# A change to a kernel

A Trainium2 kernel in raw Bass. Each change is traced through the code before it is run; then its result is given, and at the end why.

## The inputs

From the reference program:

~~~python
D_MODEL = 1024
BATCH = 1
SEQ = 256
DEPTH = 2
HEAD_DIM = 64
ROPE_THETA = 10000.0
A_Q_HEADS = 8
A_KV_HEADS = 2
A_WINDOW = 128
A_BLOCK = 128
B_Q_HEADS = 8
B_Q_RANK = 256
B_IDX_HEADS = 8
B_IDX_DIM = HEAD_DIM
B_TOPK_MAX = 256
B_QBLOCK = 128
C_HEADS = 16
C_BLOCK = 256
C_TOPK = 3
C_QCHUNK = 16
D_FF = 4 * D_MODEL
N_EVEN = (DEPTH + 1) // 2
N_ODD = DEPTH // 2
DN_ALPHA = (2 * DEPTH) ** 0.25
DN_BETA = (8 * DEPTH) ** -0.25
LN_EPS = 1e-5
RMS_EPS = 1e-6
AB_WIDTHS = (A_Q_HEADS * HEAD_DIM, A_KV_HEADS * HEAD_DIM, A_KV_HEADS * HEAD_DIM,
             B_Q_RANK, HEAD_DIM, HEAD_DIM, B_IDX_DIM, B_IDX_HEADS)
AB_IN_WIDTH = sum(AB_WIDTHS)
AB_MIX_WIDTH = (A_Q_HEADS + B_Q_HEADS) * HEAD_DIM
C_WIDTH = C_HEADS * HEAD_DIM
N_A_LAYERS = DEPTH // 2
N_B_LAYERS = DEPTH - N_A_LAYERS
HGRN_EXPAND = 128
HGRN_HEADS = D_MODEL // HGRN_EXPAND
HGRN_DK = HGRN_EXPAND
HGRN_DV = D_MODEL // HGRN_HEADS
HGRN_CHUNK = 64
MLA_HEADS = 16
MLA_NOPE = 128
MLA_ROPE = 64
MLA_V = 128
def setup_inputs(seed=0):
    out = dict(first_inputs(seed))
    for name, value in second_inputs(seed + 1).items():
        if name != "x":
            out[name + "_2"] = value
    return out
def setup_inputs(seed=0):
    import zlib
    import numpy as np
    out = dict(_drawn_inputs(seed))
    spreads = {}
    factors = {'ab_q_norm': 8.0,
     'ab_sinks': 6.295,
     'hgrn_norm_2': 3.351,
     'hgrn_g_norm_2': 4.693,
     'mla_norm_2': 8.0,
     'mla_q_norm_2': 8.0,
     'kv_in_norm_2': 8.0,
     'kv_norm_2': 8.0,
     'final_norm_2': 8.807,
     'mlp_norm_2': 4.258}
    for name, (base, spread) in spreads.items():
        noise = np.random.default_rng([zlib.crc32(name.encode()), seed]).standard_normal(out[name].shape)
        drawn = base * np.exp(spread * noise) if base else spread * noise
        out[name] = __import__('jax').numpy.asarray(drawn.astype(out[name].dtype))
    for name, factor in factors.items():
        out[name] = (out[name] * factor).astype(out[name].dtype)
    return out
~~~

## The kernel

This version passes the check below. Parts that the changes do not touch are left out, as marked.

~~~python
import math
import concourse.bass as bass
from concourse import mybir
from contextlib import ExitStack
D = 1024
SEQ = 256
P = 128
TT = SEQ // P
KT = D // P
HD = 64
D_FF = 4 * D
HEADS_A, KV_A, HEADS_B, HEADS_C = 8, 2, 8, 16
TOPK = min(256, SEQ // 4)
IDX_HEADS = 8
HG_HEADS = 8
# ... lines 16 to 22 left out
SLOTS = 4
AB = 0
# ... lines 25 to 39 left out
NCOLS = _at
# ... lines 41 to 49 left out
    for _ in range(n - 1):
# ... lines 51 to 55 left out
HTF = 0
ADAW = HTF + 2048
ADAC = ADAW + 3 * D
GATE = ADAC + 3 * D
SCR = GATE + D
ARENA = SCR + 7424
SUMS = (2, 2, 3, 2)
START_BUFS = 8
def START_BUF(A, i):
    at = (ADAW, ADAW + D, SCR, SCR + D, SCR + 2 * D, SCR + 3 * D, SCR + 4 * D, SCR + 5 * D)[i % START_BUFS]
    return A[:, at:at + D]
def two_block_kernel(nc, stream, ada_w, ada_b, x, x_t, pos, cols, ln_g, ln_b, sinks, g_norm, final_norm,
# ... lines 68 to 73 left out
    with ctx:
        def sb(name, shape, dt=f32):
            return ctx.enter_context(nc.sbuf_tensor(name, shape, dt))
        def sem(name):
            return ctx.enter_context(nc.semaphore(name))
# ... lines 79 to 85 left out
        A = sb("A", [P, ARENA])
        ident = sb("ident", [P, P])
        perm = sb("perm", [P, P])
        ones = sb("ones", [P, P])
# ... lines 90 to 92 left out
        cosT = sb("cosT", [P, SEQ])
        sinT = sb("sinT", [P, SEQ])
        vec = sb("vec", [P, NCOLS])
        silu_c = sb("silu_c", [P, KT])
        zero8 = sb("zero8", [P, KT])
        sc_c = sb("sc_c", [P, KT])
        bi_c = sb("bi_c", [P, KT])
        tmp_c = sb("tmp_c", [P, 4, KT])
# ... lines 101 to 112 left out
        banks = ctx.enter_context(nc.psum_tensor("banks", [P, 8, 512], f32))
        B = [banks[:, i, :] for i in range(8)]
        level_ps = [banks[:, i:i + 2, :].rearrange("p b c -> p (b c)") for i in (4, 6)]
        def arena(at, *shape):
            n = 1
            for s in shape:
                n *= s
            v = A[:, at:at + n]
            if len(shape) == 2:
                v = v.rearrange("p (a b) -> p a b", a=shape[0])
            return v
        def two(v):
            return v.rearrange("p (a b) -> p a b", a=2)
        hTf = arena(HTF, KT, SEQ)
        cT_f = arena(HTF + 1024, 2, SEQ)
        ada_acc, gate_r = arena(ADAC, 3 * D), arena(GATE, D)
# ... lines 129 to 134 stand in the diff
        def ada_part(part):
            return arena(ADAW + D * part, D)
        def adas_before(s_, k=0, part=0):
            return KT * (0, 2, 4, 7)[s_] + SUMS[s_] * k + part
        late_w = [arena(SCR + 5120 + D * i, D) for i in range(2)]
        N = arena(SCR, TT, D)
        rows = arena(SCR + 2048, 2, D)
        u_f = arena(SCR + 4096, 2, 512)
# ... lines 143 to 145 left out
        AB_QK = SCR
        AB_TOK = SCR + 16 * 256
        AB_CQ = AB_TOK + 512
        AB_IX = AB_CQ
        AB_TMP = AB_IX + 768
        TURNED = HTF + 1536
# ... lines 152 to 154 left out
        C_V, C_QK = SCR, SCR + 2048
        C_TMP = C_QK + 4096
        H_Q, H_K, H_F, H_V, H_G, H_ST = 0, 2048, 4096, 6144, 8192, 10240
# ... lines 158 to 176 left out
        raw_full = [sem(f"raw_full{i}") for i in range(SLOTS)]
        ld_start = [sem(f"ld_start{i}") for i in range(START_BUFS)]
        (hi_done, lo_done, unit_done, fill_done, fill_read, u_ready, v_step, y_done, y_read, rstd_ready,
         n_ready, pair_turned, pair_f, pair_ready, x_ready) = map(sem, (
            "hi_done", "lo_done", "unit_done", "fill_done", "fill_read", "u_ready", "v_step", "y_done", "y_read",
            "rstd_ready", "n_ready", "pair_turned", "pair_f", "pair_ready", "x_ready"))
        ld_xt = [sem(f"ld_xt{i}") for i in range(2)]
# ... lines 184 to 195 stand in the diff
         out_ready, stored, duo_scores, duo_max, duo_exp, duo_diag, duo_turned, duo_probs, duo_out, duo_hi, duo_ready) = map(sem, (
            "ix_ps", "ix_relu", "ix_used", "chosen", "e_done", "silu_done", "lb_in", "lb_exp", "lv_ps", "lv_used", "s01_done",
            "ho_ps", "ho_sq", "ho_read", "sq_done", "half_ready", "staged", "o_ready", "out_ready", "stored", "duo_scores", "duo_max",
# ... lines 199 to 201 left out
        def duo(g):
            buf = [A[:, HTF + 768 * (g % 2) + 384 * e:][:, 0:384] for e in range(2)]
# ... lines 204 to 224 left out
        STAGE = {"hg": (HTF, HTF + 512), "la": (TURNED, TURNED), "lb": (HTF, HTF + 512)}
# ... lines 226 to 228 left out
        def fills(u, form, src, reader, dsts):
            return [("fill", u, i, len(dsts), form, src, reader, d) for i, d in enumerate(dsts)]
        LAG, DUO_LAG = 3, 2
        def whole(s_, k):
            return [("ada", s_, k, part) for part in range(SUMS[s_])]
        def turn_pair(name, j):
            return [("turn", name, j)]
        def rest(u):
            return [("rest", u)]
        def downs(u0, groups, after=None):
            s, n_ = [], len(groups)
            for j, g in enumerate(groups):
                if j < n_ - 2:
                    s += [("down", u0 + j, g, j == 0)] + (after or {}).get(j, []) + rest(u0 + j + SLOTS)
            return s + [("last", u0 + n_ - 2, groups[-2:])]
        def ab_steps():
# ... lines 245 to 266 stand in the diff
                if i < TOPK // 16:
# ... lines 268 to 278 stand in the diff
                taken, parts[:] = parts[:n_], parts[n_:]
                return taken
            s = []
            for j in range(4):
                s += fills(CU + j, "N", "h", "plain", [arena(C_V, TT, D)[:, :, 256 * j:256 * j + 256]])
# ... lines 284 to 289 left out
            rope = lambda j: [("rope", C_TMP, TURNED, C_QK + 512 * j, 512)]
# ... lines 291 to 294 left out
                s += (score(c) + exps(c) if c >= 0 else []) + fills(u, "T", "h", "rope", [C_TMP]) + rest(u - 1 + SLOTS)
# ... lines 296 to 375 left out
        block = ctx.enter_context(nc.Block())
        @block.sync
        def _(sp):
            def load(u, s):
                sp.dma_start(raw[:, s, :], stream[u]).then_inc(raw_full[s], 16)
            def load_start(i):
                if i >= START_BUFS:
                    sp.wait_ge(ada_used, i - START_BUFS + 1)
                part, k = i // KT, i % KT
                sp.dma_start(START_BUF(A, i), ada_w[0, k, :, D * part:D * part + D]).then_inc(ld_start[i % START_BUFS], 16)
# ... lines 386 to 400 stand in the diff
            sp.wait_ge(bias_col, 1)
            sp.wait_ge(consts_ready, 2)
            for (k0, k1), buf in gate_bufs[:-1]:
                sp.dma_start(buf.rearrange("p (k n) -> p k n", n=D),
                             ada_w[0, k0:k1, :, 2 * D:3 * D].rearrange("k p n -> p k n")).then_inc(ld_gate, 16)
            for u in (6, 7):
                sp.wait_ge(lo_done, u + 1 - SLOTS)
                load(u, u - SLOTS)
            with sp.Fori(2, UNITS // SLOTS) as i:
                for s in range(SLOTS):
                    sp.wait_ge(lo_done, SLOTS * i + (s + 1 - SLOTS))
                    load(SLOTS * i + s, s)
            for u in range(UNITS // SLOTS * SLOTS, UNITS):
                sp.wait_ge(lo_done, u + 1 - SLOTS)
                load(u, u % SLOTS)
            for t in range(TT):
# ... lines 417 to 426 stand in the diff
            held = {}
            ready = {}
            made = {}
            led = set()
            def claim(b):
                if b in held:
                    pe.wait_ge(*held[b])
# ... lines 434 to 443 left out
            def fill(u, part, parts, form, src, reader):
# ... lines 445 to 449 left out
                if u not in led:
# ... lines 451 to 462 left out
                    else:
                        for a in range(1 if form == "Th" else 2):
                            o = bank[:, 256 * a:256 * a + 256]
                            for k in range(kts):
# ... lines 467 to 470 left out
                                if form == "N":
                                    at = P * a
                                    last = mm3(o, hh[:, k, at:at + P], hl[:, k, at:at + P], wh[:, k, 0:256],
                                               wl[:, k, 0:256], k == 0, k == kts - 1)
                                else:
                                    at = 256 * part + P * a
# ... lines 477 to 484 left out
            def lead(units):
                for t in range(TT):
                    if t == 1:
                        groups(1)
                    for i, u in enumerate(units):
# ... lines 490 to 494 left out
                        for k in range(KT):
                            if i == 0 and k % 4 == 0:
                                pe.wait_ge(pair_ready, n["pair"] - 1 + k // 4)
                            at = P * t
# ... lines 499 to 584 left out
            def duo_pv(g):
# ... lines 586 to 591 left out
                for t in range(TT):
                    for e in range(2):
                        m = pe.matmul(B[3][64 * e:64 * e + 64, P * t:256], d["v"][e][t],
                                      d["p"][e][:, 0:256] if t == 0 else d["p"][e][:, 256:384], start=t == 0, stop=t == 1,
                                      skip_group_check=True)
# ... lines 597 to 610 left out
            def qk(k):
# ... lines 612 to 615 left out
                for t in range(TT):
# ... lines 617 to 620 left out
                    m = pe.matmul(bank[:, 256 * t:256 * t + P], ident_b[:, :], causal_b[:, :], start=False, stop=True,
                                  skip_group_check=True)
# ... lines 623 to 630 left out
            def pv(k):
# ... lines 632 to 638 left out
                pe.matmul(B[7][:, P:2 * P], pt[:, 2 * P:3 * P], h["v"][1], start=False, stop=True,
                          skip_group_check=True).then_inc(pv_done, 1)
            def mlp(m, u0, s_gate):
# ... lines 642 to 671 left out
                pe.wait_ge(gate_read, n["gates"])
# ... lines 673 to 683 left out
                if s_gate:
# ... lines 685 to 687 left out
                    mm.then_inc(gate_ps, 1)
                    n["gates"] += 1
                    held[3] = (gate_read, n["gates"])
                weights(D_unit(u0, k))
                pe.wait_ge(u_ready, PAIRS * m + k)
                down_last(D_unit(u0, k - 1), [(u_hi[j], u_lo[j]) for j in ((k - 1) % 2, k % 2)],
                          lambda: pe.wait_ge(u_ready, PAIRS * m + k + 1))
                n["fill"] += PAIRS
# ... lines 696 to 708 stand in the diff
            pe.wait_ge(consts_ready, 1)
            for step in STEPS:
                kind, a = step[0], step[1:]
# ... lines 712 to 733 stand in the diff
                    fill(*a[0:6])
                elif kind == "rope":
                    pe.wait_ge(turn_f, n["turn"] + 1)
                    claim(2)
# ... lines 738 to 741 left out
                elif kind == "turn2":
                    n["c"] += 1
                    pe.wait_ge(consts_ready, 2)
# ... lines 745 to 751 left out
                elif kind == "index":
                    h = a[0]
                    if h == 0:
                        pe.wait_ge(*ready[(AB + 3, 0)])
                        pe.wait_ge(*ready[(AB + 4, 1)])
                        pe.wait_ge(gate_read, n["gates"])
# ... lines 758 to 766 left out
                elif kind == "duo":
                    g, first, last = a
                    if g == first:
                        pe.wait_ge(gate_read, n["gates"])
# ... lines 771 to 782 left out
                elif kind == "score":
                    if a[0] == 8:
                        pe.wait_ge(gate_read, n["gates"])
# ... lines 786 to 808 left out
                elif kind in ("down", "last"):
                    u, g = a[0], a[1]
                    if kind == "down" and a[2]:
                        if n["y"]:
                            pe.wait_ge(y_read, n["y"])
                        pe.wait_ge(gate_read, n["gates"])
# ... lines 815 to 832 left out
                elif kind == "bound":
                    b, what, _, _, second, units = a
# ... lines 835 to 895 left out
        def _(act):
            n = dict(fill=0, rope=0, pair=0, rstd=0, e=0, x=0, part=0, gates=0)
            def hi(u, s, k):
# ... lines 899 to 901 left out
                act.activation(w_hi[:, s, :], raw[:, s, :], ACT.Copy).then_inc(hi_done, 1)
# ... lines 903 to 938 left out
            def duo_copies(g):
                for e in range(2):
                    act.wait_ge(duo_turned, 2 * g + e + 1)
                    act.activation(duo(g)["p"][e], B[6 + e][:, 0:384], ACT.Copy).then_inc(duo_probs, 1)
            def duo_high(g):
                act.wait_ge(duo_out, g + 1)
                act.activation(duo(g)["to"][0], B[3][:, 0:256], ACT.Copy).then_inc(duo_hi, 1)
            def load_ada(s, k, part, i=0):
                act.wait_ge(ada_used, adas_before(s, k - 1, part + 1) if isinstance(i, int) else
                            3 * i + adas_before(s, k - 1, part + 1))
                src = ada_w[s, k + i] if isinstance(i, int) else ada_w[s, i + k]
                act.dma_start(ada_part(part), src[:, D * part:D * part + D]).then_inc(ld_adas[part], 16)
            def load_late(s, k, used, i=0):
                act.wait_ge(late_used, used)
                src = ada_w[s, k] if isinstance(i, int) else ada_w[s, i + k]
# ... lines 954 to 963 stand in the diff
                    act.dma_start(ada_part(part), ada_w[s, 0, :, D * part:D * part + D]).then_inc(ld_adas[part], 16)
            def mlp(m, u0, s_ada, s_gate):
# ... lines 966 to 978 left out
                if s_gate:
                    act.wait_ge(late_zero, m + 1)
                    act.dma_start(gate_r[0:1, :], ada_b[s_gate:s_gate + 1, 2 * D:3 * D]).then_inc(late_bias, 16)
# ... lines 982 to 993 left out
                for k in (PAIRS - 2, PAIRS - 1):
                    relu(k, k % 2, T_unit(u0, k))
                    ahead(T_unit(u0, k))
                    if k < PAIRS - 1:
                        ahead(D_unit(u0, k - 1))
                        if s_ada:
                            for part in range(SUMS[s_ada]):
                                load_ada(s_ada, KT - 1, part)
# ... lines 1002 to 1007 stand in the diff
                for h in range(2):
                    ins = act.activation(gate_r[:, 512 * h:512 * h + 512], B[b + h][:, :], ACT.Identity, bias=ones[:, 0:1])
                ins.then_inc(gate_read, 1)
                n["gates"] += 1
            act.dma_start(start_bias, ada_b[0:1, 0:2 * D]).then_inc(ld_bias, 16)
            act.wait_ge(ld_vec, 16)
            act.activation(silu_c[:, :], vec[:, 0:KT], ACT.Exp, scale=-1.0).then_inc(c_exp, 1)
# ... lines 1015 to 1024 stand in the diff
                        for k in (2 * j, 2 * j + 1):
                            ins = act.activation(hTf[:, k, :], hTf[:, k, :], ACT.Identity, scale=sc_c[:, k:k + 1],
                                                 bias=bi_c[:, k:k + 1])
                        ins.then_inc(pair_f, 1)
# ... lines 1029 to 1051 stand in the diff
                    u, part, parts, form, src, reader, dst = a
                    if part == parts - 1:
                        act.wait_ge(unit_done, u + 1)
# ... lines 1055 to 1059 left out
                    if u == ML + 5 and part == 0:
                        act.wait_ge(roped, n["rope"])
                    if reader == "plain":
                        if len(dst.shape) == 3:
                            act.activation(dst, two(bank[:, :]), ACT.Copy).then_inc(fill_read, 1)
                        else:
                            act.activation(dst, bank[:, :], ACT.Copy).then_inc(fill_read, 1)
                    elif reader == "rope":
# ... lines 1068 to 1071 left out
                        act.activation(A[:, dst + 512 * (r % 2):][:, 0:w], bank[:, 0:w], ACT.Copy).then_inc(turn_f, 1)
# ... lines 1073 to 1108 left out
                elif kind == "duo":
                    g, first, last = a
# ... lines 1111 to 1129 left out
                elif kind == "head":
# ... lines 1131 to 1142 left out
                    if 0 <= k - 2 < MLA_HEADS:
# ... lines 1144 to 1146 left out
                        act.activation(head(k - 2)["pp"][1], B[6][:, 0:384], ACT.Copy).then_inc(pt_done, 1)
                elif kind == "turn":
# ... lines 1149 to 1156 left out
                    at = STAGE[name][j % 2]
# ... lines 1158 to 1173 left out
                elif kind == "bound":
                    b, what, last_unit, scales, second, _ = a
# ... lines 1176 to 1202 left out
                    for t in range(TT):
# ... lines 1204 to 1208 left out
                        if what != "final":
                            if t == 0 and b < 3:
                                act.wait_ge(col_ready, b + 2)
# ... lines 1212 to 1222 left out
                elif kind == "hg_start":
# ... lines 1224 to 1226 left out
                    act.dma_start(cosT[:, :], rope_2[:, 0, :]).then_inc(ld_rope2, 16)
                    act.dma_start(sinT[:, :], rope_2[:, 1, :]).then_inc(ld_rope2, 16)
                    act.wait_ge(lb_in, 1)
                    act.activation(tmp_c[:, 2, :], tmp_c[:, 0, :], ACT.Exp)
                    act.activation(tmp_c[:, 3, :], tmp_c[:, 1, :], ACT.Exp).then_inc(lb_exp, 1)
                elif kind == "level" and a[0] == LEVELS:
                    for g in range(2):
                        act.wait_ge(lv_ps, 2 * LEVELS + g + 1)
                        act.activation(A[:, H_S01 + 512 * g:H_S01 + 512 * g + 512], B[6 + g][:, :],
                                       ACT.Copy).then_inc(s01_done, 1)
# ... lines 1237 to 1246 left out
                elif kind == "turn_tile":
                    t = a[0]
                    for j in range(2):
                        n["pair"] += 1
                        act.wait_ge(pair_turned, n["pair"] - 4)
                        act.activation(hTf[:, 4 * j:4 * j + 4, P * t:P * t + P],
                                       B[2 * t + j][:, :].rearrange("p (k s) -> p k s", k=4), ACT.Copy).then_inc(pair_f, 1)
        @block.vector
        def _(v):
            n = dict(step=0, plain=0, rope=0, pair=0, e=0, row=0, n=0, gates=0, x=0, y=0, sq=0, root=0, half=0, f=0, staged=0, u={})
            def link(ins):
                n["step"] += 1
                ins.then_inc(v_step, 1)
                v.wait_ge(v_step, n["step"])
# ... lines 1261 to 1306 left out
            def split_tile(t, hi, lo):
                for j in range(2):
                    c = slice(4 * j, 4 * j + 4)
                    split(hTf[:, c, P * t:P * t + P], hi[:, c, P * t:P * t + P], lo[:, c, P * t:P * t + P])
            def low(u, s):
                v.wait_ge(hi_done, u + 1)
# ... lines 1313 to 1329 stand in the diff
                    v.wait_ge(ada_used, adas_before(s, k - 1, part + 1))
                v.scalar_tensor_tensor(out=ada_acc[:, c], in0=ada_part(part), scalar=silu_c[:, k:k + 1], in1=ada_acc[:, c],
                                       op0=ALU.mult, op1=ALU.add).then_inc(ada_used, 1)
            def mlp(m, u0, s_ada, s_gate):
                p0, st = n["plain"], n["step"]
                def late(k, used, i=0):
                    at = k if isinstance(i, int) else 0
                    col = silu_c[:, k:k + 1] if isinstance(i, int) else silu_c[:, bass.ds(i + k, 1)]
                    loads = 16 * (7 * m + 1) if at == 0 else 16 * (m + 1)
                    v.wait_ge(ld_late[at], loads if isinstance(i, int) else 16 * i + (loads + 16))
                    v.wait_ge(late_used, used)
                    v.scalar_tensor_tensor(out=gate_r, in0=late_w[at], scalar=col, in1=gate_r,
                                           op0=ALU.mult, op1=ALU.add).then_inc(late_used, 1)
# ... lines 1343 to 1353 left out
                if s_gate:
                    v.memset(gate_r, 0.0).then_inc(late_zero, 1)
                square(0, 0, st, None)
                square(1, 1, st + 2, None)
                if s_ada:
                    zero_acc()
                    v.wait_ge(ld_bias, 16 * (s_ada + 1))
# ... lines 1361 to 1366 left out
                if m >= 2:
                    n["step"] = st + 4
                    for t in range(TT):
# ... lines 1370 to 1372 left out
                        link(v.tensor_scalar(ve[:, t:t + 1], ve[:, t:t + 1], 1.0 / D, RMS_EPS, ALU.mult, ALU.add))
                        link(v.reciprocal(nmr[:, t:t + 1], ve[:, t:t + 1]))
                    st = n["step"] - 4
                with v.Fori(0, LOOPS) as i:
                    for j in range(2):
                        square(2 * i + (2 + j), j, 4 * i + (st + 4 + 2 * j), 4 * i + D_unit(u0, j))
                        low_ahead(T_unit(u0, 2 + j), i)
# ... lines 1380 to 1386 stand in the diff
                                                       op0=ALU.mult, op1=ALU.add).then_inc(ada_used, 1)
                        low_ahead(D_unit(u0, 1 + j), i)
                        if s_gate and j == 1:
# ... lines 1390 to 1402 left out
            def duo_maxima(g):
                b, at = 2 * (g % 2), duo(g)["bank"]
# ... lines 1405 to 1428 left out
            def zero_acc():
                v.memset(ada_acc, 0.0).then_inc(acc_zero, 1)
            v.memset(zero8[:, :], 0.0)
            v.memset(ones[:, :], 1.0).then_inc(consts_ready, 1)
# ... lines 1433 to 1442 stand in the diff
                link(v.tensor_copy(cs, ang.bitcast(mybir.dt.int32)))
                link(v.tensor_scalar(ang, cs, rc[:, 0:1], None, ALU.mult))
                for i, quarter in enumerate((0.0, 0.25)):
                    r = arena(ANGLES + SEQ * (2 + i), SEQ)
                    link(v.tensor_scalar(cs, ang, 1.0 / TWO_PI, quarter, ALU.mult, ALU.add))
                    link(v.tensor_scalar(cs, cs, ROUNDER, None, ALU.add))
                    link(v.tensor_scalar(cs, cs, ROUNDER, None, ALU.subtract))
                    link(v.tensor_copy(r, ang))
                    for part in TWO_PI_PARTS:
                        link(v.scalar_tensor_tensor(out=r, in0=cs, scalar=-part, in1=r, op0=ALU.mult, op1=ALU.add))
                    if quarter:
                        link(v.tensor_scalar(r, r, TWO_PI / 4, None, ALU.add))
                    link(v.tensor_scalar(r, r, PI_BELOW, -PI_BELOW, ALU.min, ALU.max))
                v.wait_ge(ld_sink, 16)
                mark(v.tensor_scalar(sink_n, sink_r[:, :], -1.0, None, ALU.mult))
                r = arena(ANGLES + 2 * SEQ, SEQ)
                v.tensor_scalar(r, r, rc[:, 1:2], None, ALU.mult).then_inc(ang_ready, 1)
# ... lines 1460 to 1485 stand in the diff
                                       (3, band_b[:, P:2 * P]), (2, band_b[:, 2 * P:3 * P])):
                            ins = v.tensor_copy(dst[:, :], cst[:, i, :])
# ... lines 1488 to 1501 stand in the diff
                        zero_acc()
                elif kind == "fill":
                    u, part, parts, form, src, reader, dst = a
# ... lines 1505 to 1507 left out
                    if reader in ("silu", "forget", "gate"):
# ... lines 1509 to 1523 left out
                        else:
# ... lines 1525 to 1529 left out
                            v.tensor_scalar(k, f, -1.0, 1.0, ALU.mult, ALU.add).then_inc(silu_done, 1)
                elif kind == "rope":
                    tmp, turned_at, dst, w = a
                    r = n["rope"]
                    n["rope"] += 1
                    v.wait_ge(turn_f, r + 1)
                    v.wait_ge(trig_done, 1)
                    if w == 256:
                        v.wait_ge(ld_rope2, 32)
                    def shape(x_):
                        return two(x_) if w == 512 else x_
                    cos, sin = ((cosT[:, :].unsqueeze(1).to_broadcast([P, 2, SEQ]),
# ... lines 1542 to 1547 stand in the diff
                    v.wait_ge(turn_ps, r + 1)
                    link(v.tensor_tensor(shape(tb), shape(B[2][:, 0:w]), sin, ALU.mult))
                    v.tensor_tensor(d, d, tb, ALU.add).then_inc(roped, 1)
                elif kind == "ada":
                    ada(a[0], a[1], a[2])
# ... lines 1553 to 1605 left out
                elif kind == "duo":
                    g, first, last = a
# ... lines 1608 to 1637 left out
                elif kind == "turn":
                    name, j = a
                    at, c = STAGE[name][j % 2], slice(2 * j, 2 * j + 2)
                    split(two(A[:, at:at + 512]), *(t_[:, c, :] for t_ in TURN_TO[name]))
                elif kind == "bound":
                    b, what, last_unit, _, second, lead = a
                    if b == 0:
                        v.wait_ge(ld_x, 16)
                    if b < 4:
                        v.wait_ge(gate_read, b + 1)
# ... lines 1648 to 1834 left out
                elif kind == "hg_out":
                    t = a[0]
                    o = A[:, H_F:H_F + 2048].rearrange("p (h t v) -> p h t v", h=HG_HEADS, t=TT)[:, :, t, :]
                    gate = arena(H_G, TT, D)[:, t, :].rearrange("p (h v) -> p h v", h=HG_HEADS)
# ... lines 1839 to 1937 left out
~~~

## The check

Each version is built for the chip and then run in the instruction-level simulator with its race detector on. The run must end, and the outputs must be finite and agree with the reference within bounds. A version can fail by a data race, a semaphore race, a deadlock, NaN or inf, wrong values, a read of memory that it has not written, or a refusal by the build. The simulator fills memory that was never written with NaN and refuses most reads of bytes that still belong to an earlier tile. The race detector takes semaphore waits and drains, with what follows from them, as order. Queue order serves between TensorE's matmuls and transposes, except in the row-tile case below; on another engine it does not order a compute instruction's write after an earlier compute instruction's read, whatever the distance. It also counts as data races, when nothing orders them, two engines on one PSUM bank and 32-partition quadrant, reads included; two matmuls from different row tiles of one tiling mode into one bank and quadrant; and two Pool instructions in which different Q7 cores both read or both write the same 16 partitions, the cores being counted from each operand's start partition. A wait on an engine's compute instruction covers its earlier compute instructions. Most reads of SBUF or PSUM bytes last written under another tensor's name are refused, padding included.

## Change 1, to the kernel above

~~~diff
--- before.py
+++ after.py
@@ -129,6 +129,10 @@
         ANGLES = SCR + 6 * D
         START_CONSTS = ADAW + 2 * D
         start_bias = X[0:1, :, :].rearrange("p t d -> p (t d)")
+        mod_rows = {0: arena(ADAC, 512), "gate": arena(ADAC + 512, 512), 1: arena(HTF + 1536, 512)}
+        row_bank = {0: 4, "gate": 5, 1: 2}
+        next_bias = arena(ADAC + D, 2 * D)[0:1, :]
+        row_w = [[arena(ADAW, D), arena(ADAW + D, D)], [arena(ADAW + 2 * D, D), arena(ADAC, D)]]
         gate_bufs = [((0, 2), X[:, :, :].rearrange("p t d -> p (t d)")), ((2, 5), arena(ADAW, 3 * D)),
                      ((5, 7), arena(SCR + 2 * D, 2 * D)), ((7, 8), arena(HTF, D))]
         gate_w = [buf[:, D * i:D * i + D] for (k0, k1), buf in gate_bufs for i in range(k1 - k0)]
@@ -184,12 +188,14 @@
         ld_late = [sem(f"ld_late{i}") for i in range(2)]
         late_used, late_bias, late_zero = map(sem, ("late_used", "late_bias", "late_zero"))
         ld_adas = [sem(f"ld_ada{i}") for i in range(3)]
+        ld_rows = [[sem(f"ld_row_w{i}{j}") for j in range(2)] for i in range(2)]
+        silu_ready, row_ready = sem("silu_ready"), sem("row_ready")
         (ld_const, ld_row, ld_gate, ld_level, ld_bias, ld_sink, ld_vec, ld_pos, ld_x, ld_gn, ld_rope2, ld_fn) = map(sem, (
             "ld_const", "ld_row", "ld_gate", "ld_level", "ld_bias", "ld_sink", "ld_vec", "ld_pos", "ld_x", "ld_gn", "ld_rope2",
             "ld_fn"))
-        (consts_ready, bias_col, c_exp, ang_ready, trig_done, ada_used, gate_used, acc_zero, pool_zero, ada_col, col_ready, gate_ps, gate_read, turn_f,
+        (consts_ready, bias_col, c_exp, ang_ready, trig_done, ada_used, gate_used, acc_zero, ada_col, col_ready, gate_ps, gate_read, turn_f,
          turn_ps, roped, s_done, max_done, exp_done, t_done, pt_done, pv_done, o_done) = map(sem, (
-            "consts_ready", "bias_col", "c_exp", "ang_ready", "trig_done", "ada_used", "gate_used", "acc_zero", "pool_zero", "ada_col", "col_ready", "gate_ps",
+            "consts_ready", "bias_col", "c_exp", "ang_ready", "trig_done", "ada_used", "gate_used", "acc_zero", "ada_col", "col_ready", "gate_ps",
             "gate_read", "turn_f", "turn_ps", "roped", "s_done", "max_done", "exp_done", "t_done", "pt_done", "pv_done",
             "o_done"))
         (ix_ps, ix_relu, ix_used, chosen, e_done, silu_done, lb_in, lb_exp, lv_ps, lv_used, s01_done, ho_ps, ho_sq, ho_read, sq_done, half_ready, staged, o_ready,
@@ -245,22 +251,17 @@
             cq = A[:, AB_CQ:AB_CQ + 512]
             s = rest(1) + rest(2) + fills(AB, "N", "h", "plain", [two(cq)]) + [("norm2", cq, AB)]
             s += fills(AB + 1, "N", "h", "plain", [two(A[:, AB_TOK:AB_TOK + 512])]) + rest(3)
-            s += [("angles",), ("gate_sum", 0, 0, 1, 5, 6)]
             s += fills(AB + 2, "T", "h", "rope", [AB_TMP])
             s += [("turn2", cq, COL["ab_q"], "cq_ab", 0)] + rest(AB + 4)
             s += fills(AB + 3, "T", "h", "rope", [AB_TMP])
             rope = lambda tile: [("rope", AB_TMP, TURNED, AB_QK + 256 * tile, 512)]
-            s += rope(4) + [("gate_sum", 4, 2)] + rest(AB + 5)
+            s += rope(4) + [("gate_sum", 0, 5, 6, 0, 1)] + rest(AB + 5)
             f = fills(AB + 4, "T", "cq_ab", "rope", [AB_TMP] * 4)
-            s += [f[0]] + rope(6) + rest(AB + 6) + [("gate_sum", 5, 3), f[1]] + rope(12) + [("gate_sum", 6, 4), f[2]]
-            s += rope(14) + rest(AB + 7) + [("gate_sum", 7, 7), f[3]] + rope(8) + [("gate0",)]
-            ada_parts = [("ada", 1, k, part) for k in range(6) for part in range(2)]
-            def some(n_):
-                taken, ada_parts[:] = ada_parts[:n_], ada_parts[n_:]
-                return taken
-            s += fills(AB + 5, "T", "h", "rope", [AB_TMP]) + some(2) + rope(10)
+            s += [f[0]] + rope(6) + rest(AB + 6) + [("gate_sum", 4, 2, 3), f[1]] + rope(12) + [("gate_sum", 6, 4, 7), f[2]]
+            s += rope(14) + rest(AB + 7) + [f[3]] + rope(8) + [("gate0",)]
+            s += fills(AB + 5, "T", "h", "rope", [AB_TMP]) + rope(10)
             s += [("index", h) for h in range(3)] + rest(AB + 8)
-            s += fills(AB + 6, "T", "h", "rope", [AB_TMP]) + some(2) + rope(0)
+            s += fills(AB + 6, "T", "h", "rope", [AB_TMP]) + rope(0)
             s += [("index", h) for h in range(3, IDX_HEADS)] + rope(2) + rest(AB + 9)
             for i in range(8 + DUO_LAG):
                 s += [("duo", i, 0, 8)]
@@ -268,11 +269,12 @@
                     s += [("topk",)] * 2
                 if i == TOPK // 16 - 1:
                     s += [("chosen",)]
-                s += some(1)
+                if 1 <= i <= KT:
+                    s += [("ada_row", i - 1)]
                 if i == 6:
                     s += rest(AB + 10)
-            s += some(len(ada_parts)) + [("rows", 0, 0)]
-            return s + downs(AB + 7, [0, 1, 2, 3], {0: whole(1, 6), 1: whole(1, 7)})
+            s += [("rows", 0, 0)]
+            return s + downs(AB + 7, [0, 1, 2, 3], {0: [("row_out", 1)]})
         def c_steps():
             parts = [("ada", 3, k, part) for k in range(KT) for part in range(2)]
             def some(n_):
@@ -386,15 +388,14 @@
             sp.dma_start(vec[:, :], cols).then_inc(ld_vec, 16)
             for i in range(2 * KT):
                 load_start(i)
-            load(0, 0)
+                if i == KT + 3:
+                    load(0, 0)
             for j in range(2):
                 sp.dma_start(hTf[:, 4 * j:4 * j + 4, :], x_t[512 * j:512 * j + 512, :].rearrange("(k p) t -> p k t", p=P)).then_inc(
                     ld_xt[j], 16)
             sp.dma_start(A[:, START_CONSTS:START_CONSTS + 4 * P], consts[:, 0:4 * P]).then_inc(ld_const, 16)
-            load(1, 1)
-            load(2, 2)
-            sp.wait_ge(ada_used, adas_before(0, KT))
-            load(3, 3)
+            for u in range(1, SLOTS):
+                load(u, u)
             for u in (4, 5):
                 sp.wait_ge(lo_done, u + 1 - SLOTS)
                 load(u, u - SLOTS)
@@ -417,10 +418,6 @@
                 sp.wait_ge(out_ready, t + 1)
                 sp.dma_start(out[t * P:(t + 1) * P, :], N[:, t, :]).then_inc(stored, 16)
             sp.wait_ge(stored, 16 * TT)
-        @block.gpsimd
-        def _(pool):
-            pool.wait_ge(ada_col, 1)
-            pool.memset(ada_acc, 0.0).then_inc(pool_zero, 1)
         @block.tensor
         def _(pe):
             n = dict(fill=0, rope=0, turn=0, plain=0, e=0, pair=0, c=0, gates=0, y=0, norm=0, half=0, f=4, staged=0)
@@ -696,13 +693,38 @@
                 n["plain"] += PAIRS
                 for j in range(2):
                     held[(f0 + j) % 2] = (fill_read, n["plain"] - 1 + j)
+            def bias_rows(b, row, n_):
+                for q in range(n_):
+                    m = pe.matmul(B[b][32 * q:32 * q + 32, :], ones[0:1, 0:32], row[0:1, 512 * q:512 * q + 512], start=True,
+                                  stop=False, skip_group_check=True)
+                return m
+            def slice_rows(b, q0, k, w):
+                for q in range(2):
+                    at = 32 * (q0 + q)
+                    m = pe.matmul(B[b][at:at + 32, :], silu_c[:, k:k + 1].to_broadcast([P, 32]), w[:, 512 * q:512 * q + 512], start=False,
+                                  stop=k == KT - 1, skip_group_check=True)
+                return m
+            def row_columns(s_):
+                pe.wait_ge(row_ready, {0: 1, 1: 3}[s_])
+                for j in range(4):
+                    for q in range(4):
+                        r = slice(32 * q, 32 * q + 1)
+                        m = pe.matmul(B[q][:, j:j + 1], mod_rows[s_][r, P * j:P * j + P], ones[r, 0:1], start=True, stop=True,
+                                      skip_group_check=True)
+                m.then_inc(ada_col, 1)
+                for q in range(4):
+                    held[q] = (col_ready, s_ + 1)
             def gate(first=False):
                 if n["y"]:
                     pe.wait_ge(y_read, n["y"] - 2)
                 if first:
-                    pe.wait_ge(gate_used, KT)
-                acc = gate_r if first else ada_acc[:, 2 * D:3 * D]
+                    pe.wait_ge(row_ready, 2)
                 for h in range(2):
+                    if first:
+                        r = slice(32 * h, 32 * h + 1)
+                        m = pe.matmul(B[6 + h][:, :], ones[r, :], mod_rows["gate"][r, :], start=True, stop=True)
+                        continue
+                    acc = ada_acc[:, 2 * D:3 * D]
                     m = pe.matmul(B[4 + h][:, :], ones[:, :], acc[:, 512 * h:512 * h + 512], start=True, stop=True)
                 m.then_inc(gate_ps, 1)
                 n["gates"] += 1
@@ -712,22 +734,46 @@
                 if kind == "start":
                     n["pair"] = made["h"] = 4
                 elif kind == "finish":
-                    claim(3)
                     if a[0] == 0:
                         pe.wait_ge(ld_bias, 16)
+                        bias_rows(row_bank[0], start_bias, 4).then_inc(bias_col, 1)
+                        pe.wait_ge(silu_ready, 1)
+                        for part in range(2):
+                            for k in range(KT):
+                                pe.wait_ge(ld_start[k], 16 * (part + 1))
+                                slice_rows(row_bank[0], 2 * part, k, START_BUF(A, k)).then_inc(ada_used, 1)
+                        row_columns(0)
+                    elif a[0] == 1:
+                        for q in range(4):
+                            claim(q)
+                        row_columns(1)
+                    else:
+                        claim(3)
+                        pe.wait_ge(ada_used, adas_before(a[0], KT))
                         for j in range(2 * KT):
-                            m = pe.matmul(B[3][:, j:j + 1], start_bias[:, P * j:P * j + P], ones[0:1, 0:1], start=j == 0,
-                                          stop=False, skip_group_check=True)
-                        m.then_inc(bias_col, 1)
-                    for j in range(2 * KT):
-                        if a[0] == 0 and j % KT == 0:
-                            pe.wait_ge(ada_used, j + KT)
-                        elif j == 0:
-                            pe.wait_ge(ada_used, adas_before(a[0], KT))
-                        m = pe.matmul(B[3][:, j:j + 1], ada_acc[:, P * j:P * j + P], ones[:, 0:1], start=a[0] > 0,
-                                      stop=True, skip_group_check=True)
-                    m.then_inc(ada_col, 1)
-                    held[3] = (col_ready, a[0] + 1)
+                            m = pe.matmul(B[3][:, j:j + 1], ada_acc[:, P * j:P * j + P], ones[:, 0:1], start=True, stop=True,
+                                          skip_group_check=True)
+                        m.then_inc(ada_col, 1)
+                        held[3] = (col_ready, a[0] + 1)
+                elif kind == "gate_sum":
+                    if a[0] == 0:
+                        pe.wait_ge(ld_gate, 16 * (len(gate_bufs) + 1))
+                        bias_rows(row_bank["gate"], gate_r, 2)
+                    for i, k in enumerate(a[1:]):
+                        for h in range(2):
+                            m = pe.matmul(B[row_bank["gate"]][32 * h:32 * h + 32, :],
+                                          silu_c[:, k:k + 1].to_broadcast([P, 32]), gate_w[k][:, 512 * h:512 * h + 512], start=False, stop=a[0] + i == KT - 1, skip_group_check=True)
+                        m.then_inc(gate_used, 1)
+                elif kind == "ada_row":
+                    k = a[0]
+                    if k == 0:
+                        claim(2)
+                        pe.wait_ge(ld_bias, 32)
+                        bias_rows(row_bank[1], next_bias, 4)
+                        held[2] = (row_ready, 3)
+                    for part in range(2):
+                        pe.wait_ge(ld_rows[part][k % 2], 16 * (k // 2 + 1))
+                        slice_rows(row_bank[1], 2 * part, k, row_w[k % 2][part]).then_inc(ada_used, 1)
                 elif kind in ("gate0", "gate"):
                     gate(kind == "gate0")
                 elif kind == "fill":
@@ -954,10 +1000,7 @@
                 at = k if isinstance(i, int) else 0
                 act.dma_start(late_w[at], src[:, 2 * D:3 * D]).then_inc(ld_late[at], 16)
             def ada_begin(s):
-                if s == 1:
-                    act.wait_ge(pool_zero, 1)
-                else:
-                    act.wait_ge(acc_zero, s)
+                act.wait_ge(acc_zero, s - 1)
                 act.dma_start(ada_acc[0:1, :], ada_b[s:s + 1, :]).then_inc(ld_bias, 16)
                 for part in range(SUMS[s]):
                     act.wait_ge(ada_used, adas_before(s))
@@ -1002,6 +1045,14 @@
                 if s_gate:
                     gate_rows(2)
                 n["fill"] += PAIRS
+            def load_row(k):
+                for part in range(2):
+                    if k >= 2:
+                        act.wait_ge(ada_used, adas_before(1, k - 2, part + 1))
+                    act.dma_start(row_w[k % 2][part], ada_w[1, k, :, D * part:D * part + D]).then_inc(ld_rows[part][k % 2], 16)
+            def row_out(s_):
+                r = slice(0, 64 if s_ == "gate" else P)
+                act.activation(mod_rows[s_][r, :], B[row_bank[s_]][r, :], ACT.Copy).then_inc(row_ready, 1)
             def gate_rows(b):
                 act.wait_ge(gate_ps, n["gates"] + 1)
                 act.wait_ge(y_read, 4 * n["gates"]) if n["gates"] else None
@@ -1015,10 +1066,17 @@
             act.dma_start(rc[:, :], rope_cols).then_inc(ld_pos, 16)
             act.dma_start(sink_r[:, :], sinks.partition_broadcast(P)).then_inc(ld_sink, 16)
             act.dma_start(A[:, ANGLES:ANGLES + SEQ].bitcast(mybir.dt.int32), pos.partition_broadcast(P)).then_inc(ld_pos, 16)
+            act.dma_start(gate_r[0:1, :], ada_b[0:1, 2 * D:3 * D]).then_inc(ld_gate, 16)
+            act.wait_ge(ang_ready, 1)
+            for i, dst in enumerate((sinT, cosT)):
+                ins = act.activation(dst[:, :], arena(ANGLES + SEQ * (2 + i), SEQ), ACT.Sin)
+            ins.then_inc(trig_done, 1)
             hi(0, 0, 1)
             for step in STEPS:
                 kind, a = step[0], step[1:]
                 if kind == "finish" and a[0] == 0:
+                    act.wait_ge(ada_used, adas_before(0, KT))
+                    row_out(0)
                     act.wait_ge(col_ready, 1)
                     for j in range(4):
                         act.wait_ge(ld_xt[j // 2], 16)
@@ -1029,23 +1087,27 @@
                     n["pair"] = 4
                     for u in range(1, SLOTS):
                         hi(u, u, 1)
-                    act.wait_ge(acc_zero, 1)
-                    act.dma_start(gate_r[0:1, :], ada_b[0:1, 2 * D:3 * D]).then_inc(ld_gate, 16)
                     act.wait_ge(ld_sink, 16)
                     act.wait_ge(pair_ready, 4)
                     (k0, _), buf = gate_bufs[-1]
                     act.dma_start(buf, ada_w[0, k0, :, 2 * D:3 * D]).then_inc(ld_gate, 16)
-                elif kind == "angles":
-                    act.wait_ge(ang_ready, 1)
-                    for i, dst in enumerate((sinT, cosT)):
-                        ins = act.activation(dst[:, :], arena(ANGLES + SEQ * (2 + i), SEQ), ACT.Sin)
-                    ins.then_inc(trig_done, 1)
                 elif kind in ("gate", "gate0"):
-                    gate_rows(4)
+                    if kind == "gate0":
+                        act.wait_ge(gate_used, KT)
+                        row_out("gate")
+                    gate_rows(6 if kind == "gate0" else 4)
                     if n["gates"] == 1:
                         act.dma_start(X[:, :, :], x.rearrange("(t p) d -> p t d", p=P)).then_inc(ld_x, 16)
                     if n["gates"] == 1:
-                        ada_begin(1)
+                        act.dma_start(next_bias, ada_b[1:2, 0:2 * D]).then_inc(ld_bias, 16)
+                        for k in range(2):
+                            load_row(k)
+                elif kind == "ada_row":
+                    if a[0] + 2 < KT:
+                        load_row(a[0] + 2)
+                elif kind == "row_out":
+                    act.wait_ge(ada_used, adas_before(1, KT))
+                    row_out(1)
                 elif kind == "begin":
                     ada_begin(a[0])
                 elif kind == "fill":
@@ -1313,17 +1375,7 @@
                 v.tensor_tensor(w_lo[:, s, :], raw[:, s, :], w_hi[:, s, :], ALU.subtract).then_inc(lo_done, 1)
             def ada(s, k, part):
                 c = slice(D * part, D * part + D)
-                if s == 0:
-                    v.wait_ge(ld_start[k], 16 * (part + 1))
-                    if k:
-                        v.wait_ge(ada_used, KT * part + k)
-                        v.scalar_tensor_tensor(out=ada_acc[:, c], in0=START_BUF(A, k), scalar=silu_c[:, k:k + 1],
-                                               in1=ada_acc[:, c], op0=ALU.mult, op1=ALU.add).then_inc(ada_used, 1)
-                    else:
-                        v.tensor_scalar(ada_acc[:, c], START_BUF(A, k), silu_c[:, k:k + 1], None,
-                                        ALU.mult).then_inc(ada_used, 1)
-                    return
-                v.wait_ge(ld_adas[part], 16 * ((0 if part == 2 else KT * (s - 1)) + k + 1))
+                v.wait_ge(ld_adas[part], 16 * ((0 if part == 2 else KT * (s - 2)) + k + 1))
                 if k == 0:
                     v.wait_ge(ld_bias, 16 * (s + 1))
                 else:
@@ -1380,7 +1432,7 @@
                         if s_ada and j == 0:
                             for part in range(3):
                                 c = slice(D * part, D * part + D)
-                                v.wait_ge(ld_adas[part], 16 * i + 16 * ((0 if part == 2 else KT * (s_ada - 1)) + 1))
+                                v.wait_ge(ld_adas[part], 16 * i + 16 * ((0 if part == 2 else KT * (s_ada - 2)) + 1))
                                 v.wait_ge(ada_used, 3 * i + adas_before(s_ada))
                                 v.scalar_tensor_tensor(out=ada_acc[:, c], in0=ada_part(part),
                                                        scalar=silu_c[:, bass.ds(i, 1)], in1=ada_acc[:, c],
@@ -1433,10 +1485,7 @@
             v.wait_ge(c_exp, 1)
             link(v.tensor_scalar(tmp_c[:, 0, :], silu_c[:, :], 1.0, None, ALU.add))
             link(v.reciprocal(tmp_c[:, 1, :], tmp_c[:, 0, :]))
-            link(v.tensor_tensor(silu_c[:, :], tmp_c[:, 1, :], vec[:, 0:KT], ALU.mult))
-            for part in range(2):
-                for k in range(KT):
-                    ada(0, k, part)
+            v.tensor_tensor(silu_c[:, :], tmp_c[:, 1, :], vec[:, 0:KT], ALU.mult).then_inc(silu_ready, 1)
             def angles():
                 ang, cs = arena(ANGLES, SEQ), arena(ANGLES + SEQ, SEQ)
                 v.wait_ge(ld_pos, 32)
@@ -1460,26 +1509,29 @@
             def finish(s):
                 v.wait_ge(ada_col, s + 1)
                 shift, sc1 = B[3][:, 0:KT], B[3][:, KT:2 * KT]
+                by_bank = lambda x_: x_.rearrange("p (b k) -> p b k", b=2) if s < 2 else x_
+                if s < 2:
+                    shift, sc1 = banks[:, 0:2, 0:4], banks[:, 2:4, 0:4]
                 if s == 0:
-                    link(v.tensor_scalar(sc_c[:, :], sc1, 1.0, None, ALU.add))
-                    v.tensor_copy(bi_c[:, :], shift).then_inc(col_ready, 1)
+                    link(v.tensor_scalar(by_bank(sc_c[:, :]), sc1, 1.0, None, ALU.add))
+                    v.tensor_copy(by_bank(bi_c[:, :]), shift).then_inc(col_ready, 1)
                 else:
                     g = vec[:, COL["ln_g"] + KT * (s - 1):COL["ln_g"] + KT * s]
                     b = vec[:, COL["ln_b"] + KT * (s - 1):COL["ln_b"] + KT * s]
-                    link(v.tensor_scalar(tmp_c[:, 0, :], sc1, 1.0, None, ALU.add))
+                    link(v.tensor_scalar(by_bank(tmp_c[:, 0, :]), sc1, 1.0, None, ALU.add))
                     link(v.tensor_tensor(sc_c[:, :], tmp_c[:, 0, :], g, ALU.mult))
                     link(v.tensor_tensor(tmp_c[:, 1, :], tmp_c[:, 0, :], b, ALU.mult))
-                    v.tensor_tensor(bi_c[:, :], tmp_c[:, 1, :], shift, ALU.add).then_inc(col_ready, 1)
+                    v.tensor_tensor(by_bank(bi_c[:, :]), by_bank(tmp_c[:, 1, :]), shift, ALU.add).then_inc(col_ready, 1)
+            angles()
             for step in STEPS:
                 kind, a = step[0], step[1:]
                 if kind == "finish":
                     if a[0] == 0:
+                        low(0, 0)
                         finish(0)
-                        low(0, 0)
                         for j in range(4):
                             c = slice(2 * j, 2 * j + 2)
                             split(hTf[:, c, :], hT_hi[:, c, :], hT_lo[:, c, :])
-                        v.memset(gate_r, 0.0).then_inc(acc_zero, 1)
                         v.wait_ge(ld_const, 16)
                         cst = arena(START_CONSTS, 4, P)
                         for i, dst in ((0, ident), (1, perm), (0, ident_b), (2, causal_b), (2, band_b[:, 0:P]),
@@ -1488,14 +1540,6 @@
                         ins.then_inc(consts_ready, 1)
                 elif kind == "rest":
                     low(a[0], a[0] % SLOTS)
-                elif kind == "angles":
-                    angles()
-                elif kind == "gate_sum":
-                    v.wait_ge(ld_gate, 16 * (len(gate_bufs) + 1))
-                    for i, k in enumerate(a[1:]):
-                        v.scalar_tensor_tensor(out=gate_r, in0=gate_w[k], scalar=silu_c[:, k:k + 1], in1=gate_r,
-                                               op0=ALU.mult, op1=ALU.add).then_inc(gate_used, 1)
-                        v.wait_ge(gate_used, a[0] + i + 1)
                 elif kind in ("gate", "gate0"):
                     if kind == "gate":
                         v.wait_ge(gate_ps, a[0] + 1)
@@ -1542,6 +1586,8 @@
                                  sinT[:, :].unsqueeze(1).to_broadcast([P, 2, SEQ])) if w == 512 else
                                 (cosT[:, :], sinT[:, :]))
                     tmp += 512 * (r % 2)
+                    if dst == AB_QK + 256 * 12:
+                        v.wait_ge(gate_used, 2)
                     d, f, tb = A[:, dst:dst + w], A[:, tmp:tmp + w], A[:, turned_at:turned_at + w]
                     v.wait_ge(pair_ready, n["pair"])
                     mark(v.tensor_tensor(shape(d), shape(f), cos, ALU.mult))
~~~

### Trace

1. The hunks, in order.
- Names: `mod_rows` (ADAC, ADAC+512, HTF+1536), `row_bank` 4/5/2, `next_bias` at ADAC+D, and `row_w` over ADAW, ADAW+D, ADAW+2D and ADAC.
- Semaphores: adds `ld_rows`, `silu_ready`, `row_ready`; drops `pool_zero`.
- Steps: `angles` leaves, `gate_sum` is regrouped, `ada_row` 0..7 and `row_out` enter.
- SP: unit 0 loads earlier and the `ada_used` wait before unit 3 goes. The Pool block goes.
- PE: bias rows, slice rows, row columns; gate0 moves to banks 6/7.
- ACT: Sin and the gate bias move early, row loads and row copies enter, and `acc_zero` is rebased to s-1.
- Vector: sums 0, gate and 1 leave, `ld_adas` is rebased, `angles()` moves early, `finish` reads banks 0..3, and rope tile 12 gains a wait.

2. Start sums. PE waits `ld_bias` 16 and writes bias rows into bank 4 at partitions 0, 32, 64, 96, start=True. Do these starts clear each other? The Trainium skill (PSUM) gives the zero region as bank × written quadrants, and each M is 32, so they are independent. Slices then use start=False and add. Part 0 writes quadrants 0,1 and part 1 writes 2,3. Each row is replicated 32 times, so all 128 partitions are written before `row_out(0)`.

3. `ada_used` here. k=0 part 0 gives 1, k=7 gives 8, the last gives 16. `load_start(8)` waits for 1 and reuses buffer 0; i=15 waits for 8 and reuses buffer 7. `ld_start[k]` holds 16, then 32, with one DMA in flight each. The increment is on the second matmul of a slice, covering the first. ACT waits for `adas_before(0, 8)` = 16. Closed.

4. Row to column. `mod_rows[s_][r, P*j:...]` has K=1 at partition 32q, so four row tiles are used. Do different row tiles meet in one bank? The output is `B[q][:, j:j+1]`, so row tile q writes only bank q. `ones[r, 0:1]` starts on the same partition. Row q column chunk j is chunk 4q+j; shift is chunks 0..7, hence banks 0,1 columns 0..3, and scale banks 2,3. `finish` reads `banks[:, 0:2, 0:4]` and `banks[:, 2:4, 0:4]` into a (b k) view with b=2: matching order. Each Vector operation has one PSUM input. Later starts clear bits only, not earlier columns' data.

5. Startup waits. Is there a cycle? Vector waits `c_exp`, computes silu, then `angles()` waits `ld_pos` 32 and `ld_sink` 16, both issued earlier by ACT. ACT waits `ang_ready`, runs Sin, then `hi(0)`. Vector `low(0,0)` follows. PE's start sums need only `consts_ready` 1, `silu_ready`, bias and loads. No cycle. ANGLES spans SCR+6144..7168; the start buffers end at SCR+6144. Later AB_TMP reaches SCR+6400, while Sin reads from SCR+6656. Vector's reads of `ang` precede `ang_ready`, which ACT awaited.

6. SP's removed wait. Unit 3 is the first load of raw slot 3, so `ada_used` 16 guarded no reuse visible there. Gate buffers cover ADAW..+3D and SCR+2D..+4D, where start buffers and constants lay. SP still waits `consts_ready` 2, which follows Vector's `finish(0)` and so PE's last slice; X is guarded by `bias_col` 1, placed after the bias rows.

7. Gate sum. `ld_gate` gets one bias plus four buffers, 80, the awaited amount. Groups (5,6,0,1), (2,3), (4,7) make 8 slices with `a[0]` 0,4,6; stop falls at 6+1=7. Does a rope overwrite weights first? gate_w[5] is SCR+2048..3072 and gate_w[6] SCR+3072..4096. Ropes 4 and 6 end at SCR+2048. Rope 12 writes SCR+3072..3584 and now waits `gate_used` 2, reached after slices 5 and 6. Ropes 14, 8, 10 follow on Vector, so they are covered. Nothing printed writes bank 5 between; turn2 precedes this, but its bank is left out.

8. gate0. ACT waits `gate_used` 8, copies partitions 0..63 of bank 5 and raises `row_ready` to 2. PE then reads rows 0 and 32 into banks 6 and 7: two row tiles, two banks. ACT waits `gate_ps` 1, reads them and overwrites `gate_r`, whose bias row PE has already read. The first duo step waits `gate_read` before it may use these banks.

9. Row loads for s=1. ACT issues X, `next_bias` and rows 0,1 after `gate_ps`. row_w[1][1] covers ADAC..+1024, both mod rows: both were read by PE before `gate_ps`. ADAW..+3D held gate_w 2..4, finished at `gate_used` 8. For k=2 part 0, ACT waits 17, PE's count after k=0 part 0; for k=5 part 1, 16+6+2=24; for k=7 part 1, 28. PE waits `ld_rows` 16*(k//2+1), at most 64 for k=6,7. Each semaphore has one DMA in flight. `ada_row` k on ACT waits only for PE's same step, already reachable.

10. Bank 2. Is it still a rope bank when `ada_row` 0 starts? All ropes precede the duo steps and `claim(2)` waits for the recorded reader. `ada_row` runs at duo i=1..8 of 0..9. Visible duo banks are 3, 6 and 7; the score banks come from `duo(g)["bank"]`, left out. `row_out` waits `ada_used` 32, and `held[2]` is `row_ready` 3, the third copy.

11. mod_rows[1] at HTF+1536..2048. Duo buffers end at HTF+1536. The last rope's TURNED access is ordered through bank 2's claim, PE and `ada_used`. Does the next hTf write arrive before PE reads the row? ACT waits `col_ready` 2 in bound 0 at t=0; that follows Vector after `ada_col` 2. The exact place of finish 1 is left out. It claims banks 0..3, and Vector's `finish(1)` reads them before the bound's later N work.

12. Rebased counts. `zero_acc` first runs for s=2: `acc_zero` 1, awaited as s-1; s=3 awaits 2. `ld_bias` is 16, 32, then 48 for s=2 and 64 for s=3, equal to 16*(s+1). `ld_adas` starts at zero for s=2, so KT*(s-2) is right; part 2 is used only by s=2. `adas_before(2)` = 32 = 16+16. Zeroing ADAC, after `finish(1)`, is behind PE's reads of row_w and `next_bias`.

13. Operands. `silu_c[:, k:k+1].to_broadcast([P, 32])` is a fp32 stationary operand with step 0. Dim 0 steps one row and the later dim is an element step, the form the Trainium skill (SBUF) allows. Outputs start at 0/32/64/96 with 512 columns, one bank. No Vector reader of the new silu result runs before PE has awaited `silu_ready` and answered.

14. Weighing. Counts, buffer reuse and row tiles close on the printed lines. Residual risk lies in the unseen duo score banks and any unseen scratch at ADAW+2D. The riskiest new access is rope 12 over gate_w[6], closed by `v.wait_ge(gate_used, 2)`. The forecast is that the version passes.

Verdict before the run: it passes the check (chance of passing: 77 in 100).

### Result

The version passed the check. It also gave the right result on a Trainium2 chip.

## Why change 1 passed

A near version read memory that it had not written, or went out of bounds:

~~~text
RuntimeError: Attempt to read data for psum tensor banks (id: 1) accessed memory that's partially uninitialized
~~~

From that version to this one:

~~~diff
--- before.py
+++ after.py
@@ -696,5 +696,5 @@
             def bias_rows(b, row, n_):
                 for q in range(n_):
-                    m = pe.matmul(B[b][32 * q:32 * q + 1, :], ones[0:1, 0:1], row[0:1, 512 * q:512 * q + 512], start=True,
+                    m = pe.matmul(B[b][32 * q:32 * q + 32, :], ones[0:1, 0:32], row[0:1, 512 * q:512 * q + 512], start=True,
                                   stop=False, skip_group_check=True)
                 return m
@@ -702,5 +702,5 @@
                 for q in range(2):
                     at = 32 * (q0 + q)
-                    m = pe.matmul(B[b][at:at + 1, :], silu_c[:, k:k + 1], w[:, 512 * q:512 * q + 512], start=False,
+                    m = pe.matmul(B[b][at:at + 32, :], silu_c[:, k:k + 1].to_broadcast([P, 32]), w[:, 512 * q:512 * q + 512], start=False,
                                   stop=k == KT - 1, skip_group_check=True)
                 return m
@@ -762,7 +762,6 @@
                     for i, k in enumerate(a[1:]):
                         for h in range(2):
-                            m = pe.matmul(B[row_bank["gate"]][32 * h:32 * h + 1, :], silu_c[:, k:k + 1],
-                                          gate_w[k][:, 512 * h:512 * h + 512], start=False, stop=a[0] + i == KT - 1,
-                                          skip_group_check=True)
+                            m = pe.matmul(B[row_bank["gate"]][32 * h:32 * h + 32, :],
+                                          silu_c[:, k:k + 1].to_broadcast([P, 32]), gate_w[k][:, 512 * h:512 * h + 512], start=False, stop=a[0] + i == KT - 1, skip_group_check=True)
                         m.then_inc(gate_used, 1)
                 elif kind == "ada_row":
@@ -1053,5 +1052,6 @@
                     act.dma_start(row_w[k % 2][part], ada_w[1, k, :, D * part:D * part + D]).then_inc(ld_rows[part][k % 2], 16)
             def row_out(s_):
-                act.activation(mod_rows[s_], B[row_bank[s_]][:, :], ACT.Copy).then_inc(row_ready, 1)
+                r = slice(0, 64 if s_ == "gate" else P)
+                act.activation(mod_rows[s_][r, :], B[row_bank[s_]][r, :], ACT.Copy).then_inc(row_ready, 1)
             def gate_rows(b):
                 act.wait_ge(gate_ps, n["gates"] + 1)
~~~

The easiest place to break was the row copy. `row_out` reads whole 32-partition blocks, while `row_columns` and the first gate use only the first partition of each. ACT copies `mod_rows[s_][r, :]` from partitions 0 to 127 for sums 0 and 1, and 0 to 63 for the gate. `bias_rows` writes `B[b][32 * q:32 * q + 32, :]` with `ones[0:1, 0:32]`: four blocks make 128 partitions, two make 64. The broadcast of `silu_c` gives the slices the same height, so every copied word has been written.

The near version wrote `32 * q:32 * q + 1`, four partitions of bank 4, and copied `B[row_bank[s_]][:, :]`. The message names the psum tensor `banks` but no pair; the reader is likely `row_out(0)`, the first such copy. The gate copy took 128 partitions with only 2 written, and now takes 64.

The deciding rule, that a read of unwritten PSUM is refused, comes from the stated check and the message. On the chip the near version is not run. Its extra rows would likely be old data that `mod_rows[s_][r, P * j:P * j + P]`, with r one of partitions 0, 32, 64, 96, never uses. The PSUM page supports the rest: `start=True` clears bits only in the written quadrants, so the four groups in one bank stay independent.

The trace in hindsight. The forecast was right. Step 2 decided it: "all 128 partitions are written before `row_out(0)`"; step 8 gave the gate's 64. The recounts hold: `ld_gate` 80, `ada_used` 17, 24 and 28, `ld_rows` 64, `ld_bias` 48 and 64. Step 7 left turn2's bank open, step 10 the duo score banks, and step 11 the place of finish 1; step 12's zeroing "after `finish(1)`" also rests on lines left out. The passes settle that none of these failed in those runs, without showing the lines that order them. Step 14 ranked rope 12 riskiest; the near run points to the height of the row copy, which step 2 had already closed.

To carry over. When sums move into single rows of a PSUM bank, compare the partitions that the matmuls write with the partitions that the evacuating copy reads, for each user of a shared copy helper, even if later code uses only one row in 32.
